# A change to a kernel

A Trainium2 kernel in raw Bass. Each change is traced through the code before it is run; then its result is given, and at the end why.

## The inputs

From the reference program:

~~~python
D_MODEL = 1024
BATCH = 1
SEQ = 512
DEPTH = 2
DEC_BATCH = 8
DEC_SEQ = 4
PAST_LEN = 2048
PAGE_SIZE = 128
N_GLA = (DEPTH + 1) // 2
N_MLA = DEPTH // 2
ALPHA = (2.0 * DEPTH) ** 0.25
BETA = (8.0 * DEPTH) ** -0.25
LN_EPS = 1e-5
RMS_EPS = 1e-6
NEG_INF = -1e30
GLA_HEADS = 4
GLA_DK = D_MODEL // 2 // GLA_HEADS
GLA_DV = D_MODEL // GLA_HEADS
GLA_GATE_RANK = 16
GLA_TAU = 16.0
GLA_CHUNK = 64
GLA_IN = 2 * GLA_HEADS * GLA_DK + 2 * GLA_HEADS * GLA_DV + GLA_GATE_RANK
MLA_HEADS = D_MODEL // 128
MLA_D_NOPE = 128
MLA_D_ROPE = 64
MLA_D_V = 128
MLA_Q_LORA = 3 * D_MODEL // 4
MLA_KV_LORA = D_MODEL // 4
MLA_IN = MLA_Q_LORA + MLA_KV_LORA + MLA_D_ROPE
ROPE_THETA = 10000.0
Q_BLOCK = 128
PEER_HEADS = 8
PEER_N_KEYS = 128
PEER_N_EXPERTS = PEER_N_KEYS ** 2
PEER_TOPK = 16
PEER_D_QUERY = 256
PEER_BLOCK = 128
kernel_name = 'hybrid_gla_mla_peer_step'
~~~

The reference program's inputs, by name, type and shape:

~~~text
x_prompt: float32 [1, 512, 1024]
x_sample: float32 [8, 4, 1024]
c_prompt: float32 [1, 1024]
c_sample: float32 [8, 1024]
cache_ckv: float32 [1, 160, 128, 256]
cache_krope: float32 [1, 160, 128, 64]
state_gla: float32 [1, 8, 4, 128, 256]
page_table: int32 [8, 16]
ada_w: float32 [2, 1024, 6144]
ada_b: float32 [2, 6144]
ln_g: float32 [2, 2, 1024]
ln_b: float32 [2, 2, 1024]
gla_w_in: float32 [1, 1024, 3088]
gla_w_g2: float32 [1, 16, 512]
gla_b_g: float32 [1, 512]
gla_norm_g: float32 [1, 256]
gla_w_o: float32 [1, 1024, 1024]
mla_w_in: float32 [1, 1024, 1088]
mla_g_q: float32 [1, 768]
mla_g_kv: float32 [1, 256]
mla_w_uq: float32 [1, 768, 1536]
mla_w_uk: float32 [1, 256, 8, 128]
mla_w_uv: float32 [1, 256, 8, 128]
mla_w_o: float32 [1, 1024, 1024]
peer_w_q: float32 [2, 1024, 2048]
peer_k1: float32 [2, 128, 128]
peer_k2: float32 [2, 128, 128]
peer_u: float32 [2, 16384, 1024]
peer_v: float32 [2, 16384, 1024]
~~~

## The kernel

This version passes the check below. Parts that the changes do not touch are left out, as marked.

~~~python
import numpy as np
import concourse.bass as bass
from concourse import mybir
from contextlib import ExitStack
F32 = mybir.dt.float32
F32R = mybir.dt.float32r
I32 = mybir.dt.int32
U32 = mybir.dt.uint32
ALU = mybir.AluOpType
ACT = mybir.ActivationFunctionType
AX = mybir.AxisListType.X
P = 128
D = 1024
KC = D // P
SEQ, DEC_B, DEC_T, PAST, PAGE = 512, 8, 4, 2048, 128
NS_TOK = DEC_B * DEC_T
N = SEQ + NS_TOK
HALF = N // 2
TILES = [(i, P) for i in range(SEQ // P)] + [(SEQ // P, NS_TOK)]
NT = len(TILES)
NSEQ = 1 + DEC_B
# ... lines 22 to 28 left out
PH, NK, TOPK = 8, 128, 16
TROWS, TCOLS = 4, 4
TCAND = TROWS * TOPK + (TOPK - TROWS) * TCOLS
RING = 8
SLOT = 1024
TPG = 4
NBLK = N // 32
OHB = 8
# ... lines 37 to 43 left out
DBLK = ND // 32
STREAM = 32
HEAD_TURNS, CLOSE_TURNS, IN_BUFS, OUT_BUFS = 70, 20, 2, 3
VEC_TURNS = HEAD_TURNS + CLOSE_TURNS
PE_TURNS = NK - VEC_TURNS
def const_layout():
    at, out = 0, {}
# ... lines 51 to 63 left out
    ps, js = p[:NS_TOK], j[:, :NS_TOK]
# ... lines 65 to 87 left out
        self.eng, self.sem, self.n = eng, sem, 0
# ... lines 89 to 98 left out
        self.sem, self.base = sem, base
    def __call__(self, n):
        return self.sem, n + self.base
class Ring:
    def __init__(self, buf, landed, used):
        self.buf, self.landed, self.used = buf, landed, used
        self.loaded = self.taken = 0
    def load(self, sp, src):
        n = self.loaded
        if n >= RING:
            sp.wait_ge(self.used, n - RING + 1)
        sp.dma_start(self.buf[:, n % RING, 0:src.shape[-1]], src).then_inc(self.landed[n % RING], 16)
        self.loaded = n + 1
    def load_loop(self, sp, srcs, first, count):
        base = self.loaded
        assert base >= RING or first >= 1
        with sp.Fori(first, count) as i:
            for j in range(RING):
                n = base + j
                sp.wait_ge(self.used, (i - first) * RING + (n - RING + 1))
                sp.dma_start(self.buf[:, n % RING, :], srcs(i, j)).then_inc(self.landed[n % RING], 16)
        self.loaded = base + (count - first) * RING
    def take(self, pe):
        n = self.taken
        pe.wait_ge(self.landed[n % RING], 16 * (n // RING + 1))
        self.taken = n + 1
# ... lines 125 to 127 left out
        self.buf, self.width, self.at = buf, width, 0
# ... lines 129 to 144 left out
def build(nc, d):
    ctx = ExitStack()
    with ctx:
        sb = lambda name, w, dt=F32: ctx.enter_context(nc.sbuf_tensor(name, [P, w], dt))
        sem = lambda name: ctx.enter_context(nc.semaphore(name))
        shared = {}
        turns_taken = sem("turns_taken")
        def alone(e):
            e.sem_inc(turns_taken, 1)
        def mark(name, per_use):
            handle, base = shared.get(name, (None, 0))
            handle = handle or sem(name)
            shared[name] = (handle, base + per_use)
            return Mark(handle, base)
        ring_buf = sb("ring", RING * SLOT)[:, :].rearrange("p (s c) -> p s c", c=SLOT)
# ... lines 160 to 162 left out
        modT = sb("modT", 2 * 4 * KC * NSEQ)[:, :].rearrange("p (l w k s) -> p l w k s", l=2, w=4, s=NSEQ)
# ... lines 164 to 171 left out
        arena_buf = sb("arena", arena_w)
        ps = ctx.enter_context(nc.psum_tensor("ps", [P, 8, 512], F32))
        picks = NK // TPG * ROWS
        top = arena_w - 3 * picks
# ... lines 176 to 181 left out
        K = {name: con[:, a:a + n] for name, (a, n) in lay.items()}
        ident = K["ident"]
        ring = Ring(ring_buf, [sem(f"slot{i}_landed") for i in range(RING)], sem("slots_used"))
        used = ring.used
        con_in, x_in, stage_over = sem("con_in"), sem("x_in"), sem("stage_over")
        dve_chain = Steps(nc.vector, sem("dve_step"))
        stages, plan = [], [0]
        def reserve(n):
            plan[0] += n
            return plan[0] - n
        def transpose(pe, out, in_):
            return pe.transpose(out, in_, ident[0:in_.shape[0], 0:in_.shape[0]])
        rows_made = sem("rows_made")
        rows_plan = [0]
        class RowProduct:
# ... lines 197 to 200 left out
            def tile(self, pe, t, src, bank, row=0):
                np_ = TILES[t][1]
                for s in range(4):
# ... lines 204 to 209 left out
                    if t == NT - 1:
                        mm.then_inc(used, 1)
                if t < NT - 1:
                    mm.then_inc(rows_made, 1)
            def quarter(self, pe, slots, src, bank, row, s):
# ... lines 215 to 219 left out
                mm.then_inc(used, 1)
# ... lines 221 to 224 left out
            def wait(self, e, g, t):
                if t < NT - 1:
                    e.wait_ge(rows_made, self.base + 4 * g + t + 1)
                else:
                    e.wait_ge(used, self.first_slot + 4 * (g + 1))
        class RowsOfU:
# ... lines 231 to 238 left out
            def here(self, e, b):
                e.wait_ge(*self.stored[b % OUT_BUFS](self.stores(b)))
            def all_here(self, e):
                for b in range(NK - OUT_BUFS, NK):
                    self.here(e, b)
            def buffers(self, b):
                if b < HEAD_TURNS and self.l == 0:
                    flat = x.rearrange("p t c -> p (t c)")
                    at = 0
                else:
                    flat, at = arena_buf, top - (IN_BUFS + OUT_BUFS) * D
                slot = lambda i: flat[:, at + i * D:at + (i + 1) * D]
# ... lines 251 to 256 left out
            def store(self, e, b):
# ... lines 258 to 265 left out
                else:
                    e.wait_ge(*self.copied(2 * (b - VEC_TURNS) + 2))
                    e.dma_start(u_rows.rearrange("(i n) f -> n i f", n=NK)[b], out).then_inc(self.stored[v].sem, 16)
            def step(self, e, b):
                if b >= IN_BUFS:
                    self.read(e, b - IN_BUFS)
                e.dma_start(self.buffers(b)[0], d["peer_uT"][self.l, b]).then_inc(self.landed[b % IN_BUFS].sem, 16)
# ... lines 273 to 282 left out
            def turn(self, e, a, b):
                for n in range(a, b):
                    got, out = self.buffers(n)
                    e.wait_ge(*self.landed[n % IN_BUFS](16 * (n // IN_BUFS + 1)))
# ... lines 287 to 290 left out
            def turn_on_pe(self, e, n, h):
                m = 2 * (n - VEC_TURNS) + h
                if h == 0:
                    e.wait_ge(*self.landed[n % IN_BUFS](16 * (n // IN_BUFS + 1)))
# ... lines 295 to 299 left out
            def copy_on_act(self, e, n, h):
                m = 2 * (n - VEC_TURNS) + h
                if h == 0:
                    self.here(e, n - OUT_BUFS)
                e.wait_ge(*self.seen(m + 1))
                o = self.buffers(n)[1].rearrange("p (a k r) -> p k a r", a=4, k=KC)[:, 4 * h:4 * h + 4]
                e.activation(o, ps[:, 3 + h, :].rearrange("p (k a r) -> p k a r", k=4, a=4), ACT.Copy).then_inc(self.copied.sem, 1)
        def pair(b):
# ... lines 308 to 377 stand in the diff
            xT_ps, hT_done, tmp_done = mark("xT_ps", KC + 1), mark("hT_done", KC), mark("hT_tmp", 2)
            shift, scale = modT[:, l, 2 * which], modT[:, l, 2 * which + 1]
            def sp(e):
                pass
            def pe(e):
                e.wait_ge(x_in, 16 * NT)
# ... lines 384 to 392 left out
            def act(e):
                for k in range(KC):
                    e.wait_ge(*xT_ps(k + 1))
                    e.activation(hT[:, k, 0:SEQ], ps[:, k % 4, :], ACT.Identity,
                                 bias=shift[:, k, 0:1], scale=scale[:, k, 0:1]).then_inc(hT_done.sem, 1)
            def dve(e):
# ... lines 399 to 404 left out
                e.tensor_tensor(o, tmp, spread(shift), ALU.add).then_inc(tmp_done.sem, 1)
            return sp, pe, act, dve, lambda e: None
        def stage_close(l, which, w_o=None, yT=None, turner=None):
# ... lines 408 to 415 left out
            rows_in, z_ready, var_ready, std_ready, coef_ready, x_std, x_gained = (mark(*s) for s in (
# ... lines 417 to 428 left out
            def pool(e):
                e.wait_ge(*rows_in(64))
# ... lines 431 to 453 left out
            def act(e):
                e.dma_start(gate[:, 0], d["mod"][0:1, y0:y0 + D].broadcast_to([P, D])).then_inc(rows_in.sem, 16)
                e.dma_start(gate[0:NS_TOK, 1], d["mod"][1:NSEQ, y0:y0 + D].unsqueeze(1).broadcast_to(
                    [DEC_B, DEC_T, D])).then_inc(rows_in.sem, 16)
                r = 2 * l + which
                e.dma_start(lng, d["ln_g"][r:r + 1, :].broadcast_to([P, D])).then_inc(rows_in.sem, 16)
                e.dma_start(lnb, d["ln_b"][r:r + 1, :].broadcast_to([P, D])).then_inc(rows_in.sem, 16)
# ... lines 461 to 466 left out
            def dve(e):
# ... lines 468 to 483 left out
                def statistics(t, np_):
# ... lines 485 to 489 left out
                    e.tensor_scalar(rstd[r, one], mv[r, t, 1:2], LN_EPS, None, ALU.add).then_inc(var_ready.sem, 1)
# ... lines 491 to 498 left out
                e.wait_ge(*rows_in(64))
                if w_o is None:
                    e.wait_ge(x_in, x_moved(l, 1))
                else:
                    if (l, which) == (0, 0):
                        e.wait_ge(x_in, 32 * NT)
# ... lines 505 to 519 left out
        def stage_gla(turner):
# ... lines 521 to 543 left out
            base = reserve(24)
# ... lines 545 to 547 left out
            first = lambda name, n: mark(name, n).sem
# ... lines 549 to 593 left out
            def pe(e):
                def head_product(m):
                    slot = ring.take(e)
# ... lines 597 to 709 left out
            def act(e):
# ... lines 711 to 736 left out
                for g in range(4):
                    for t, np_ in TILES:
                        vr.wait(e, g, t)
                        o = (vtok if g < 2 else rtok)[0:np_, t, (g % 2) * 512:(g % 2 + 1) * 512]
                        e.activation(o, ps[0:np_, bank_vr(g, t), :], ACT.Copy if g < 2 else ACT.Silu).then_inc(vr_done, 1)
                for t, np_ in TILES:
# ... lines 743 to 746 left out
                    e.activation(hT[:, :, cols(t, np_)], v[:, :, 0:np_], ACT.Copy).then_inc(oT_done, 1)
            def dve(e):
# ... lines 749 to 804 left out
                def statistics(t, np_):
# ... lines 806 to 813 left out
                    e.tensor_scalar(rstd[0:np_], mv[0:np_, :, 1], LN_EPS, None, ALU.add).then_inc(ovar, 1)
# ... lines 815 to 889 left out
        def stage_search(l, turner):
# ... lines 891 to 906 left out
            q_rows = RowProduct(4, reserve(16))
            ITEMS = [(g, t) for g in range(4) for t in range(4)] + [(3, 4)]
            NI = len(ITEMS)
            last = NI - 1
            QBANKS, SAMPLE_BANK = 2, 2
            bank_of = lambda n: n % QBANKS if n < last else SAMPLE_BANK
            UNITS = [(t, t * P, PH) for t in range(4)] + [(4, 4 * P, PH // SPREAD)]
            slots_at = lambda g, t: t * P + (2 * g * TOPK if t < 4 else 0)
            turns_upto = lambda n: VEC_TURNS + 2 * n + min(n, 4)
            turns_of = lambda n: range(turns_upto(n), turns_upto(n + 1))
# ... lines 917 to 923 stand in the diff
                for s in range(RING):
                    ring.load(e, d["peer_wq"][l, s])
                e.wait_ge(stage_over, 4 * (here - 1))
                for n, (g, t) in enumerate(ITEMS):
                    for b in turns_of(n):
                        turner.step(e, b)
                    if 3 <= n < 3 + RING:
                        ring.load(e, d["peer_wq"][l, RING + n - 3])
                for b in (NK - 2, NK - 1):
                    turner.store(e, b)
            def pool(e):
                e.dma_start(keyT, d["peer_keyT"][l]).then_inc(keys_in.sem, 16)
                for n in range(NI):
# ... lines 937 to 939 left out
                    for h in range(2):
                        e.tensor_tensor(ev[:, 0, h], ev[:, 0, h], step1[:, h].unsqueeze(1).broadcast_to(sh), ALU.mult)
                        ins = e.tensor_tensor(ev[:, 1, h], ev[:, 1, h], If[:, n % 2, 2 * h + 1].unsqueeze(1).broadcast_to(sh), ALU.mult)
                    ins.then_inc(eq_used.sem, 1)
            def pe(e):
                def queries(n):
# ... lines 946 to 948 left out
                    if n >= QBANKS:
                        e.wait_ge(*qn_done(n - QBANKS + 1))
# ... lines 951 to 962 left out
                for n in range(NI):
                    if n < last:
                        queries(n + 1)
                    e.wait_ge(*qn_done(n + 1))
                    if n:
                        e.wait_ge(*qT_done(n))
                    for j in range(4):
                        mm = transpose(e, ps[:, 5, j * P:(j + 1) * P], qn[:, n % 2, j * P:(j + 1) * P])
                    mm.then_inc(qT_ps.sem, 1)
                    e.wait_ge(*qT_done(n + 1))
# ... lines 973 to 988 left out
            def act(e):
# ... lines 990 to 993 left out
                def standardise(n):
                    v = n % 2
                    e.wait_ge(*qcoef(n + 1))
                    if n >= 2:
                        e.wait_ge(*qT_ps(n - 1))
# ... lines 999 to 1001 left out
                    ins.then_inc(qn_done.sem, 1)
                for n in range(NI):
                    deviation(n)
                    standardise(n)
                    e.wait_ge(*qT_ps(n + 1))
                    e.activation(qT[:, n % 2], ps[:, 5, :], ACT.Copy).then_inc(qT_done.sem, 1)
# ... lines 1008 to 1010 left out
                    e.activation(s1[:, n % 2], ps[:, 6 + n % 2, :], ACT.Copy).then_inc(sc_done.sem, 1)
# ... lines 1012 to 1018 left out
            def dve(e):
                S_ = dve_chain
                def variance(n, step, before):
# ... lines 1022 to 1033 left out
                    if n >= 2:
                        e.wait_ge(*qn_done(n - 1))
                    e.tensor_scalar(rstd[:, v], mv[:, v, :, 1], LN_EPS, None, ALU.add).then_inc(qvar.sem, 1)
# ... lines 1037 to 1055 left out
                def rank_sums(n, step):
                    at = slots_at(*ITEMS[n])
                    return top16(e, step, 2, lambda h: cand[:, h], lambda h: cand2[:, h],
                                 lambda h: G[:, at + h * TOPK:at + (h + 1) * TOPK], lambda h: Ju[:, h])
                def decode(n):
# ... lines 1061 to 1074 left out
                    rows = lambda h: e.tensor_tensor(ev[:, 0, h], place[:, h].unsqueeze(2).broadcast_to(sh),
# ... lines 1076 to 1085 left out
                def gather(n):
                    at = slots_at(*ITEMS[n])
# ... lines 1088 to 1092 left out
                at = None
                for step in range(3):
                    at = variance(0, step, at)
                coefficients(0)
                for n in range(last + 2):
# ... lines 1098 to 1116 left out
                    if keys:
                        S_.need(ka)
                        e.sem_inc(s1_used.sem, 1)
# ... lines 1120 to 1127 left out
                for t, at, heads in UNITS:
                    v = heads_of(G, at, heads)
                    e.tensor_tensor(heads_of(gd, at, heads), v, v[:, :, 0:1].broadcast_to([P, heads, TOPK]), ALU.subtract).then_inc(diff_done.sem, 1)
                for t, at, heads in UNITS:
# ... lines 1132 to 1135 left out
                    e.tensor_tensor(heads_of(G, at, heads), v, total.unsqueeze(2).broadcast_to([P, heads, TOPK]), ALU.mult).then_inc(gates_done.sem, 1)
# ... lines 1137 to 1139 left out
                for at, j, n in ((PICK * P, 0, TPG), (4 * P, TPG, 1)):
                    w = slice(at, at + n * turns)
                    of = lambda a: a[:, w].rearrange("p (c j) -> p c j", j=n)
                    e.scalar_tensor_tensor(out=to(pick_u)[:, :, j:j + n], in0=of(E1), scalar=float(NK), in1=of(E2), op0=ALU.mult, op1=ALU.add)
                    S_(e.tensor_scalar(gd[:, w], E1[:, w], float(l * NK), float(NK), ALU.add, ALU.mult))
                    e.tensor_tensor(to(pick_v)[:, :, j:j + n], of(gd), of(E2), ALU.add)
# ... lines 1146 to 1149 left out
        def top16(e, step, n, src, rest, val, idx):
            for j in range(n):
                if step == 0:
                    ins = e.max(val(j)[:, 0:8], src(j))
                elif step == 1:
                    e.max_index(idx(j)[:, 0:8], val(j)[:, 0:8], src(j))
                    ins = e.match_replace(rest(j), val(j)[:, 0:8], src(j), -3.0e38)
                elif step == 2:
                    ins = e.max(val(j)[:, 8:16], rest(j))
# ... lines 1159 to 1171 stand in the diff
            def over_blocks(e, body):
                with e.Fori(0, NBLK // 2) as i:
# ... lines 1174 to 1179 stand in the diff
                        if q % 2:
                            e.wait_ge(*oh1_done(i * 8 + (4 * u + q // 2 + 1)))
                        if q % 2 or q == 0:
# ... lines 1183 to 1193 stand in the diff
                    e.wait_ge(*cur_done(i * 2 + (u + 1)))
                    for q in range(1, 8, 2):
                        g = i * 16 + (8 * u + q)
                        e.wait_ge(*oh_read(g + 1))
                        alone(e)
                        for k in range(4):
                            c = 4 * q + k
# ... lines 1201 to 1207 stand in the diff
                    e.tensor_copy(cur[:, u], slotT[:, :, bass.ds(b * 32, 32)]).then_inc(cur_done.sem, 1)
                    e.wait_ge(*cur_done(b + 1))
                    for q in range(8):
                        g = i * 16 + (8 * u + q)
                        e.wait_ge(*oh_read(g + 1))
                        if q % 2 == 0:
                            for w, oh in enumerate((oh1, oh2) if q else (oh1,)):
                                sh = [P, 4, NK]
                                ins = e.tensor_tensor(oh[:, q % OHB], K["iota"].unsqueeze(1).broadcast_to(sh),
                                                      cur[:, u, w, 4 * q:4 * q + 4].unsqueeze(2).broadcast_to(sh), ALU.is_equal)
                        if q % 2 or q == 0:
                            for k in range(4):
                                c = 4 * q + k
                                ins = e.tensor_scalar(oh2[:, q % OHB, k], K["iota"], cur[:, u, 1, c:c + 1], cur[:, u, 2, c:c + 1],
# ... lines 1222 to 1228 stand in the diff
                def body(i, u):
                    e.wait_ge(*stored[u](i * 16 + 16))
                    def gating(q):
                        e.wait_ge(*oh2_done(i * 16 + (8 * u + q + 1)))
                        for k in range(4):
                            c = 4 * q + k
                            ins = e.activation(oh2[:, q % OHB, k], oh2[:, q % OHB, k], ACT.Copy, scale=cur[:, u, 2, c:c + 1])
                        ins.then_inc(gated_done.sem, 1)
                    gating(2)
                    for q in range(8):
                        if q in (0, 2):
                            gating(q + 4)
# ... lines 1241 to 1247 stand in the diff
                for u in range(2):
# ... lines 1249 to 1257 stand in the diff
            Y = A(KC, ND)
            y_sample = A(D)
            gel = [Y[:, 0], Y[:, 1], A(ND), A(ND)]
            gt = [x.rearrange("p t c -> p (t c)")[:, v * DBLK * P:(v + 1) * DBLK * P].rearrange("p (b n) -> p b n", n=P) for v in range(2)]
            assert 2 * DBLK * P <= 3 * D
            xrow = A(2, D)
            v_rows_buf = A(TPG, D)
# ... lines 1265 to 1267 left out
            u_got = [flat[:, j * D:(j + 1) * D] for j in range(TPG)] + [x[:, 3]]
# ... lines 1269 to 1272 left out
            turns = NK // TPG
            base = reserve(turns * RING)
# ... lines 1275 to 1284 left out
            def sp(e):
                def turn(i, first=False):
                    for j in range(RING):
                        n, tt = base + j, j % TPG
                        if first:
                            e.wait_ge(used, n - RING + 1)
# ... lines 1291 to 1293 left out
                        src = d["peer_uT"][l, bass.ds(t, 1)].rearrange("a p c -> (a p) c") if j < TPG else d["peer_v"][l][:, bass.ds(t * D, D)]
                        e.dma_start(ring_buf[:, n % RING, :], src).then_inc(ring.landed[n % RING], 16)
# ... lines 1296 to 1299 left out
                e.wait_ge(x_in, x_moved(l, 0))
                e.wait_ge(*g_mul(n_slots))
                for i, np_ in TILES:
# ... lines 1303 to 1306 left out
                    e.dma_start(x[0:np_, i], x_kept[i * P:i * P + np_]).then_inc(x_in, 16)
            def pe(e):
# ... lines 1309 to 1317 left out
                def output(t):
# ... lines 1319 to 1321 left out
                    for m in range(KC):
                        if m >= KEPT:
                            e.wait_ge(*y_read(t * (KC - KEPT) + (m - KEPT + 1)))
                        rows = slice(m * P, (m + 1) * P)
# ... lines 1326 to 1335 left out
                e.sem_inc(y_ps.sem, 1)
# ... lines 1337 to 1358 left out
            def act(e):
                def hi_part(t, j):
                    n, tt = base + j, j % TPG
                    e.wait_ge(ring.landed[n % RING], t * 16 + 16 * (n // RING + 1))
                    if j < TPG:
                        e.activation(uR[:, tt % 2, 0], ring_buf[:, n % RING, :], ACT.Copy).then_inc(u_hi.sem, 1)
                    else:
                        e.activation(vR[:, tt, 0], ring_buf[:, n % RING, :], ACT.Copy).then_inc(v_hi.sem, 1)
# ... lines 1367 to 1371 left out
                def a_hi(t, tt):
                    e.wait_ge(*g_mul(t * TPG + (tt + 1)))
                    e.activation(aR[:, 0, tt], gel[tt], ACT.Copy).then_inc(a_hi_done.sem, 1)
                def gates(t, v):
                    src = d["G"][0:DBLK].rearrange("b p c -> p b c")[:, :, bass.ds(t * (TPG * 32), TPG * 32)]
                    e.dma_start(gt[v], src).then_inc(g_in[v].sem, 16)
# ... lines 1378 to 1406 left out
                e.sem_inc(h_read.sem, 2)
                e.wait_ge(x_in, x_moved(l, 0))
# ... lines 1409 to 1411 left out
                e.activation(o, hT[:, :, SEQ:N].unsqueeze(2).broadcast_to([P, KC, SPREAD, NS_TOK]), ACT.Copy).then_inc(h_split.sem, 1)
                e.activation(hR[:, 0], hT[:, :, 0:ND], ACT.Copy).then_inc(h_split.sem, 1)
# ... lines 1414 to 1423 left out
            def pool(e):
                def fetch(rows, at, to, here, s):
                    e.indirect_dma_start(to, None, rows, bass.IndirectOffsetOnAxis(at[:, s:s + 1].bitcast(U32), 0)).then_inc(here.sem, 16)
# ... lines 1427 to 1437 left out
                e.wait_ge(x_in, x_moved(l, 0))
# ... lines 1439 to 1561 left out
        def stage_latent(turner):
# ... lines 1563 to 1581 left out
            base = reserve(9)
            lat_rows = RowProduct(2, base)
            rows_in, ss_done, raw_done = sem("mla_rows_in"), sem("sumsq_done"), sem("raw_done")
# ... lines 1585 to 1606 left out
            def pe(e):
# ... lines 1608 to 1612 left out
                slot = ring.take(e)
# ... lines 1614 to 1688 left out
            qn_done, ql_ps, ql_done, rp_done = sem("qnope_done"), sem("qlat_ps"), sem("qlat_done"), sem("qrope_done")
# ... lines 1690 to 1706 left out
            def pe2(e):
# ... lines 1708 to 1741 left out
                for h in range(MH):
                    slot = ring.take(e)
# ... lines 1744 to 1803 left out
            def dve2(e):
                S_ = dve_chain
                def rope_pair(hp):
# ... lines 1807 to 1811 left out
                    src = pair(5)
# ... lines 1813 to 1890 left out
            def fetch(e, reg, b, to, src, landed):
                for q in range(NPAGE):
# ... lines 1893 to 1895 left out
                    e.dma_start(to[:, b % 2, q], src[bass.ds(pg, 1)].rearrange("a p n -> (a p) n")).then_inc(landed[b % 2], 16)
# ... lines 1897 to 1914 left out
            def pe3(e):
# ... lines 1916 to 1927 left out
                def values(b):
# ... lines 1929 to 1938 left out
                    for j in range(GPAGES):
                        for w in range(PGROUPS):
                            mm = e.matmul(ps[rows_of(w), 4 + b % 2, 0:KVL], prT[:, b % 2, j * P + NS_TOK * w:j * P + NS_TOK * (w + 1)],
                                          vals[:, b % 2, GPAGES * w + j], start=(j == 0), stop=(j == GPAGES - 1),
                                          skip_group_check=True)
# ... lines 1944 to 1979 left out
            def act3(e):
# ... lines 1981 to 1983 left out
                e.activation(lat_own[0:NS_TOK].rearrange("p b c -> p (b c)"), ps[0:NS_TOK, 2:6, :].rearrange("p b n -> p (b n)"),
                             ACT.Copy).then_inc(s_exp, 1)
# ... lines 1986 to 1993 left out
            def dve3(e):
# ... lines 1995 to 2043 left out
                e.tensor_tensor(own_f[r], ident[r, 0:NS_TOK].unsqueeze(1).broadcast_to(sh), fg[r, PGROUPS].unsqueeze(2).broadcast_to(sh),
# ... lines 2045 to 2047 left out
                e.tensor_tensor(fold_f, K["fold"].unsqueeze(1).broadcast_to(sh), back.unsqueeze(2).broadcast_to(sh), ALU.mult).then_inc(side_dve, 1)
                e.wait_ge(side_pe, LATENTS)
                v = ps[:, 6, :].rearrange("p (c b h t) -> p c h b t", c=2, b=DEC_B, h=MH)
                for c in range(2):
                    ins = e.tensor_copy(olS[:, c].rearrange("p h (b t) -> p h b t", t=DEC_T), v[:, c])
                ins.then_inc(side_dve, 1)
                e.wait_ge(*u_ps(1))
                e.tensor_copy(hT[:, :, SEQ:N], ps[:, 0, 0:MH * 32].rearrange("p (h n) -> p h n", h=MH)).then_inc(u_done.sem, 1)
            page_stage = [len(stages)]
            stages.append((sp3, pe3, act3, dve3, pool3))
# ... lines 2058 to 2064 stand in the diff
        stages.append(stage_modulate(0, 0))
        rows0 = RowsOfU(0)
        stages.append(stage_gla(rows0))
        stages.append(stage_close(0, 0, w_o="gla_wo", turner=rows0))
        peer(0, rows0)
        stages.append(stage_modulate(1, 0))
        rows1 = RowsOfU(1)
        stage_latent(rows1)
        stages.append(stage_close(1, 0, w_o="mla_wo", turner=rows1))
        peer(1, rows1)
        y_out = mark("gate_rows_in", 16 * NT)
        def store(e):
            for t, np_ in TILES:
                e.dma_start(d["o_y"][t * P:t * P + np_], x[0:np_, t]).then_inc(y_out.sem, 16)
            e.wait_ge(*y_out(16 * NT))
        stages.append((lambda e: None, lambda e: None, store, lambda e: None, lambda e: None))
# ... lines 2081 to 2103 left out
def kernel(x_prompt, x_sample, c_prompt, c_sample, cache_ckv, cache_krope, state_gla, page_table, ada_w, ada_b,
# ... lines 2105 to 2111 left out
    def rows(w):
# ... lines 2113 to 2157 left out
    d["mod"] = nc.dram_tensor("mod_rows", (NSEQ, 12 * D), F32, kind="Internal").ap()
    d["G"] = nc.dram_tensor("gates_dense", (NBLK, P, NK * 32), F32, kind="Internal").ap()
# ... lines 2160 to 2173 left out
~~~

## The check

Each version is built for the chip and then run in the instruction-level simulator with its race detector on. The run must end, and the outputs must be finite and agree with the reference within bounds. A version can fail by a data race, a semaphore race, a deadlock, NaN or inf, wrong values, a read of memory that it has not written, or a refusal by the build. The simulator fills memory that was never written with NaN and refuses most reads of bytes that still belong to an earlier tile.

## Change 1, to the kernel above

~~~diff
--- before.py
+++ after.py
@@ -308,70 +308,100 @@
             return ps[:, b:b + 2, 0:HALF]
         def halves(a):
             return a.rearrange("p (h n) -> p h n", h=2)
+        CGROUPS = 4
+        KSTEPS = KC // CGROUPS
+        rows_of_cgroup = lambda j: slice(NS_TOK * j, NS_TOK * (j + 1))
+        def ada_partial(pe, bank, cond, slot_of, h, step, last_use):
+            for j in range(CGROUPS):
+                k = CGROUPS * step + j
+                mm = pe.matmul(ps[rows_of_cgroup(j), bank, :], cond[:, k], slot_of(k)[:, h * 512:(h + 1) * 512],
+                               start=(step == 0), stop=(step == KSTEPS - 1), skip_group_check=True)
+                if last_use:
+                    mm.then_inc(used, 1)
+            return mm
         def stage_ada():
             A = Arena(arena_buf, arena_w)
-            G6 = 12
+            G6 = 6
             rows, bias = A(G6 * D), A(G6 * D)
             cT = A(KC, NSEQ)
-            condT = A(KC, NSEQ)
+            cond = A(KC, NS_TOK)
+            parts = A(2, D)
             base = reserve(G6 * RING)
-            c_in, bias_in, cond_ready = mark("u_turn_in0", 16).sem, sem("ada_bias_in"), mark("u_copied", 1).sem
+            c_in, bias_in, cond_ready = mark("u_turn_in0", 16).sem, mark("ada_bias_io", 32).sem, mark("u_copied", 2).sem
             row_done, rows_saved = sem("mod_row_done"), bias_in
-            colT_ps, colT_done = mark("u_turn_ps", 2).sem, mark("u_turned", 4).sem
+            colT_ps, colT_done = mark("u_turn_ps", 1).sem, mark("u_turned", 2).sem
+            parts_done, rows_ps = mark("q_var__ada_parts", G6), mark("qT_ps__ada_rows_ps", G6)
             def sp(e):
                 e.dma_start(con[:, :], d["con"][:, 0:ncon]).then_inc(con_in, 16)
                 e.dma_start(cT, d["cT"]).then_inc(c_in, 16)
-                for j in range(RING):
-                    ring.load(e, d["ada_w"][j])
-                for t, np_ in TILES:
-                    e.dma_start(x[0:np_, t, :], d["x"][t * P:t * P + np_, :]).then_inc(x_in, 16)
-                ring.load_loop(e, lambda i, j: d["ada_w"][i * RING + j], 1, G6)
+                for n in range(G6 * RING):
+                    ring.load(e, d["ada_w"][n])
+                    if n == RING - 1:
+                        for t, np_ in TILES:
+                            e.dma_start(x[0:np_, t, :], d["x"][t * P:t * P + np_, :]).then_inc(x_in, 16)
             def pool(e):
-                e.dma_start(bias[0:NSEQ], d["ada_b"].broadcast_to([NSEQ, G6 * D])).then_inc(bias_in, 16)
-                e.wait_ge(row_done, G6 + 2)
-                e.dma_start(d["mod"], rows[0:NSEQ]).then_inc(rows_saved, 16)
+                e.dma_start(bias[0:NSEQ], d["ada_b"][:, 0:G6 * D].broadcast_to([NSEQ, G6 * D])).then_inc(bias_in, 16)
+                e.wait_ge(row_done, G6)
+                e.dma_start(d["mod"][:, 0:G6 * D], rows[0:NSEQ]).then_inc(rows_saved, 16)
                 e.wait_ge(rows_saved, 32)
             def act(e):
                 e.wait_ge(c_in, 16)
-                e.activation(condT, cT, ACT.Silu).then_inc(cond_ready, 1)
+                e.wait_ge(cond_ready, 1)
+                e.activation(cond[:, :, 0:NSEQ], cT, ACT.Silu).then_inc(cond_ready, 1)
             def pe(e):
-                e.wait_ge(cond_ready, 1)
-                with e.Fori(0, G6 // 2) as i:
-                    for u in range(2):
-                        e.wait_ge(row_done, i * 2 + (u + 1))
-                        for k in range(KC):
-                            n = u * RING + k
-                            e.wait_ge(ring.landed[k], i * 32 + 16 * (u + 1))
-                            for h in range(2):
-                                mm = e.matmul(ps[0:NSEQ, 2 * u + h, :], condT[:, k, :],
-                                              ring_buf[:, k, h * 512:(h + 1) * 512], start=(k == 0), stop=(k == KC - 1))
-                            mm.then_inc(used, 1)
+                def fold(n):
+                    e.wait_ge(*parts_done(n + 1))
+                    if n >= 2:
+                        e.wait_ge(row_done, n - 1)
+                    for h in range(2):
+                        mm = e.matmul(ps[0:NS_TOK, 4 + 2 * (n % 2) + h, :], K["fold"], parts[:, n % 2, h * 512:(h + 1) * 512], start=True, stop=True)
+                    mm.then_inc(rows_ps.sem, 1)
+                e.wait_ge(cond_ready, 2)
+                e.wait_ge(con_in, 16)
+                for n in range(G6):
+                    if n >= 2:
+                        e.wait_ge(*parts_done(n - 1))
+                    for step in range(KSTEPS):
+                        for k in range(CGROUPS * step, CGROUPS * (step + 1)):
+                            e.wait_ge(ring.landed[k], 16 * (n + 1))
+                        for h in range(2):
+                            mm = ada_partial(e, 2 * (n % 2) + h, cond, lambda k: ring_buf[:, k], h, step, h == 1)
+                    if n:
+                        fold(n - 1)
+                fold(G6 - 1)
                 ring.taken = G6 * RING
-                e.wait_ge(row_done, G6 + 2)
-                e.wait_ge(con_in, 16)
-                for l in range(2):
-                    for w, q in enumerate((0, 1, 3, 4)):
-                        for k in range(KC):
-                            o = (w * KC + k) * NSEQ
-                            src = (l * 6 + q) * D + k * P
-                            mm = transpose(e, ps[:, 4 + l, o:o + NSEQ], rows[0:NSEQ, src:src + P])
-                    mm.then_inc(colT_ps, 1)
+                e.wait_ge(row_done, G6)
+                for w, q in enumerate((0, 1, 3, 4)):
+                    for k in range(KC):
+                        o = (w * KC + k) * NSEQ
+                        mm = transpose(e, ps[:, 0, o:o + NSEQ], rows[0:NSEQ, q * D + k * P:q * D + (k + 1) * P])
+                mm.then_inc(colT_ps, 1)
             def dve(e):
+                e.memset(cond, 0.0).then_inc(cond_ready, 1)
                 e.wait_ge(bias_in, 16)
-                e.sem_inc(row_done, 2)
-                with e.Fori(0, G6 // 2) as i:
-                    for u in range(2):
-                        e.wait_ge(used, i * 16 + 8 * (u + 1))
-                        o = bass.ds((i * 2 + u) * D, D)
-                        e.tensor_tensor(rows[0:NSEQ, o], ps[0:NSEQ, 2 * u:2 * u + 2, :].rearrange("p a b -> p (a b)"),
-                                        bias[0:NSEQ, o], ALU.add).then_inc(row_done, 1)
-                for l in range(2):
-                    e.wait_ge(colT_ps, l + 1)
-                    v = ps[:, 4 + l, 0:4 * KC * NSEQ].rearrange("p (w r) -> p w r", w=4)
-                    o = modT[:, l].rearrange("p w k s -> p w (k s)")
-                    e.tensor_copy(o[:, 0:4:2], v[:, 0:4:2]).then_inc(colT_done, 1)
-                    e.tensor_scalar(o[:, 1:4:2], v[:, 1:4:2], 1.0, None, ALU.add).then_inc(colT_done, 1)
+                def row_out(n):
+                    e.wait_ge(*rows_ps(n + 1))
+                    o = slice(n * D, (n + 1) * D)
+                    b = 4 + 2 * (n % 2)
+                    e.tensor_tensor(rows[0:NSEQ, o], ps[0:NSEQ, b:b + 2, :].rearrange("p a b -> p (a b)"),
+                                    bias[0:NSEQ, o], ALU.add).then_inc(row_done, 1)
+                for n in range(G6):
+                    e.wait_ge(used, base + RING * (n + 1))
+                    if n >= 2:
+                        e.wait_ge(*rows_ps(n - 1))
+                    b = 2 * (n % 2)
+                    e.tensor_copy(parts[:, n % 2], ps[:, b:b + 2, :].rearrange("p a b -> p (a b)")).then_inc(parts_done.sem, 1)
+                    if n:
+                        row_out(n - 1)
+                row_out(G6 - 1)
+                columns_out(e, 0, 0, colT_ps, 1, colT_done)
             return sp, pe, act, dve, pool
+        def columns_out(e, l, bank, ready, n, done):
+            e.wait_ge(ready, n)
+            v = ps[:, bank, 0:4 * KC * NSEQ].rearrange("p (w r) -> p w r", w=4)
+            o = modT[:, l].rearrange("p w k s -> p w (k s)")
+            e.tensor_copy(o[:, 0:4:2], v[:, 0:4:2]).then_inc(done, 1)
+            e.tensor_scalar(o[:, 1:4:2], v[:, 1:4:2], 1.0, None, ALU.add).then_inc(done, 1)
         def stage_modulate(l, which):
             A = Arena(arena_buf, arena_w)
             tmp = A(KC, DEC_B, DEC_T)
@@ -917,7 +947,7 @@
             assert A.at <= top - (IN_BUFS + OUT_BUFS) * D and turns_upto(NI) == NK
             keys_in, slot_ps, slot_done = mark("keys_in", 16), mark("slot_ps", 1), mark("slotT_done", 2)
             qvar, qstd, qcoef, qn_done, qT_ps, qT_done, sc_ps, sc_done, s1_used, eq_done, eq_used, top_done = (mark(s, NI) for s in (
-                "q_var", "q_std", "q_coef", "qn_done", "qT_ps", "qT_done", "score_ps", "score_done", "scores_ranked",
+                "q_var__ada_parts", "q_std", "q_coef__ada_biased", "qn_done", "qT_ps__ada_rows_ps", "qT_done__ada_rows", "score_ps__ada_parts_ps", "score_done", "scores_ranked",
                 "place_onehot", "place_times_key", "top_done"))
             diff_done, gexp_done, gates_done = (mark(s, NT) for s in ("gate_diff", "gate_exp", "gates_done"))
             def sp(e):
@@ -1159,13 +1189,28 @@
                 else:
                     ins = e.max_index(idx(j)[:, 8:16], val(j)[:, 8:16], rest(j))
             return ins
-        def stage_gates(l):
+        def stage_gates(l, turner):
             A = Arena(arena_buf, arena_w)
             slotT = A(3, N)
             NBLK = DBLK
             cur = A(2, 3, 32)
             oh1, oh2 = A(OHB, 4, NK), A(OHB, 4, NK)
             gb = A(2, NK * 32)
+            ada = l == 0
+            if ada:
+                G6 = NBLK // 2
+                cT, cond = A(KC, NSEQ), A(KC, NS_TOK)
+                parts = A(2, 512)
+                rows = A(G6 * D)
+                assert A.at <= top - (IN_BUFS + OUT_BUFS) * D
+                bias = A(G6 * D)
+                used_base, ring_base = reserve(G6 * RING), [0]
+                c_in, rows_io, bias_in, cond_ready = mark("u_turn_in0", 16), mark("ada_bias_io", 16), mark("gate_rows_in", 16), mark("u_copied", 2)
+                colT_ps, colT_done, biased = mark("u_turn_ps", 1), mark("u_turned", 2), mark("q_coef__ada_biased", 2)
+                parts_ps, parts_done, rows_ps, rows_done = mark("score_ps__ada_parts_ps", G6), mark("q_var__ada_parts", 2 * G6), mark("qT_ps__ada_rows_ps", 2 * G6), mark("qT_done__ada_rows", 2 * G6 + 2)
+            GBANKS = 6 if ada else 8
+            bank_of = lambda u, q: (8 * u + q) % GBANKS
+            since = lambda u, q: 8 if not ada else 6 if 8 * u + q >= GBANKS or 8 * u + q in (4, 5) else 4
             cur_done, oh1_done, oh2_done, oh_read, g_out, gated_done = (mark(*s) for s in (
                 ("slot_cur", NBLK), ("onehot1", 4 * NBLK), ("onehot2", 8 * NBLK), ("onehots_read", 8 * NBLK + OHB), ("G_copied", 8 * NBLK + 8), ("onehot2_gated", 3 * NBLK)))
             stored = [mark(f"G_stored{i}", 16 * ((NBLK + 1 - i) // 2 + 1)) for i in range(2)]
@@ -1174,6 +1219,28 @@
                     for u in range(2):
                         body(i, u)
             def pe(e):
+                def modulation(i, u, q):
+                    slot = lambda k: ring_buf[:, (ring_base[0] + k) % RING]
+                    if u == 0 and q < 2 * KSTEPS:
+                        h, step = divmod(q, KSTEPS)
+                        if q == 0:
+                            e.wait_ge(*rows_done(i * 2 + 2))
+                        if h == 0:
+                            for k in range(CGROUPS * step, CGROUPS * (step + 1)):
+                                n = ring_base[0] + k
+                                e.wait_ge(ring.landed[n % RING], i * 16 + 16 * (n // RING + 1))
+                        mm = ada_partial(e, 6 + h, cond, slot, h, step, h == 1)
+                        if h == 0 and step == KSTEPS - 1:
+                            mm.then_inc(parts_ps.sem, 1)
+                    if u == 1 and q in (3, 5):
+                        h = (q - 3) // 2
+                        e.wait_ge(*parts_done(i * 2 + (h + 1)))
+                        o = ps[0:NS_TOK, 6 + h, :]
+                        e.matmul(o, K["fold"], parts[:, h], start=True, stop=True).then_inc(rows_ps.sem, 1)
+                if ada:
+                    ring_base[0] = ring.taken
+                    e.sem_inc(rows_done.sem, 2)
+                    e.wait_ge(*cond_ready(2))
                 def body(i, u):
                     for q in range(8):
                         g = i * 16 + (8 * u + q)
@@ -1183,11 +1250,21 @@
                             e.wait_ge(*oh2_done(g + 1))
                         else:
                             e.wait_ge(*gated_done(i * 6 + (3 * u + q // 2)))
-                        e.wait_ge(*g_out(g + 1))
+                        e.wait_ge(*g_out(g + (9 - since(u, q))))
                         for k in range(4):
-                            mm = e.matmul(ps[:, q, k * NK:(k + 1) * NK], oh1[:, q % OHB, k], oh2[:, q % OHB, k], start=True, stop=True)
+                            mm = e.matmul(ps[:, bank_of(u, q), k * NK:(k + 1) * NK], oh1[:, q % OHB, k], oh2[:, q % OHB, k], start=True, stop=True)
                         mm.then_inc(oh_read.sem, 1)
+                        if ada:
+                            modulation(i, u, q)
                 over_blocks(e, body)
+                if ada:
+                    ring.taken += G6 * RING
+                    e.wait_ge(*biased(2))
+                    for w, m in enumerate((0, 1, 3, 4)):
+                        for k in range(KC):
+                            o = (w * KC + k) * NSEQ
+                            mm = transpose(e, ps[:, 6, o:o + NSEQ], rows[0:NSEQ, m * D + k * P:m * D + (k + 1) * P])
+                    mm.then_inc(colT_ps.sem, 1)
             def pool(e):
                 e.sem_inc(oh_read.sem, OHB)
                 def body(i, u):
@@ -1201,7 +1278,13 @@
                             ins = e.tensor_scalar(oh1[:, q % OHB, k], K["iota"], cur[:, u, 0, c:c + 1], None, ALU.is_equal)
                         ins.then_inc(oh1_done.sem, 1)
                 over_blocks(e, body)
+                if ada:
+                    e.wait_ge(*biased(2))
+                    e.dma_start(d["mod"][:, G6 * D:], rows[0:NSEQ]).then_inc(rows_io.sem, 16)
+                    e.wait_ge(*rows_io(16))
             def dve(e):
+                if ada:
+                    e.memset(cond, 0.0).then_inc(cond_ready.sem, 1)
                 e.wait_ge(*oh_read(OHB))
                 def body(i, u):
                     b = i * 2 + u
@@ -1222,7 +1305,18 @@
                                                       ALU.is_equal, ALU.mult)
                         ins.then_inc(oh2_done.sem, 1)
                 over_blocks(e, body)
+                if ada:
+                    e.wait_ge(*bias_in(16))
+                    for a, b in ((0, G6 - 1), (G6 - 1, G6)):
+                        e.wait_ge(*rows_done(2 * b + 2))
+                        w = slice(a * D, b * D)
+                        e.tensor_tensor(rows[0:NSEQ, w], rows[0:NSEQ, w], bias[0:NSEQ, w], ALU.add).then_inc(biased.sem, 1)
+                    columns_out(e, 1, 6, *colT_ps(1), colT_done.sem)
             def act(e):
+                if ada:
+                    e.wait_ge(*c_in(16))
+                    e.wait_ge(*cond_ready(1))
+                    e.activation(cond[:, :, 0:NSEQ], cT, ACT.Silu).then_inc(cond_ready.sem, 1)
                 e.sem_inc(g_out.sem, 8)
                 for u in range(2):
                     e.sem_inc(stored[u].sem, 16)
@@ -1241,7 +1335,18 @@
                         g = i * 16 + (8 * u + q)
                         e.wait_ge(*oh_read(g + 1 + OHB))
                         o = gb[:, u].rearrange("p (i n) -> p n i", n=32)[:, 4 * q:4 * q + 4]
-                        e.activation(o, ps[:, q, :].rearrange("p (n i) -> p n i", n=4), ACT.Copy).then_inc(g_out.sem, 1)
+                        e.activation(o, ps[:, bank_of(u, q), :].rearrange("p (n i) -> p n i", n=4), ACT.Copy).then_inc(g_out.sem, 1)
+                        if ada and u == 0 and q in (3, 5):
+                            h = (q - 3) // 2
+                            if h:
+                                e.wait_ge(used, i * RING + (used_base + RING))
+                            else:
+                                e.wait_ge(*parts_ps(i + 1))
+                            e.activation(parts[:, h], ps[:, 6 + h, :], ACT.Copy).then_inc(parts_done.sem, 1)
+                        if ada and u == 1 and q in (5, 7):
+                            h = (q - 5) // 2
+                            e.wait_ge(*rows_ps(i * 2 + (h + 1)))
+                            e.activation(rows[0:NSEQ, bass.ds(i * D + h * 512, 512)], ps[0:NSEQ, 6 + h, :], ACT.Copy).then_inc(rows_done.sem, 1)
                     e.wait_ge(*g_out(i * 16 + (8 * u + 16)))
                     e.dma_start(d["G"][bass.ds(i * 2 + u, 1)].rearrange("b p c -> (b p) c"), gb[:, u]).then_inc(stored[u].sem, 16)
                 over_blocks(e, body)
@@ -1249,9 +1354,29 @@
                     e.wait_ge(*stored[u](16 * (1 + (NBLK + 1 - u) // 2)))
             here = len(stages)
             def sp(e):
+                def rows_in(i):
+                    for j in range(RING):
+                        n = ring_n + j
+                        e.wait_ge(used, i * RING + (n - RING + 1))
+                        src = d["ada_w"][bass.ds((i + G6) * RING + j, 1)].rearrange("a p c -> (a p) c")
+                        e.dma_start(ring_buf[:, n % RING, :], src).then_inc(ring.landed[n % RING], 16)
+                if ada:
+                    ring_n = ring.loaded
+                    ring.loaded += G6 * RING
+                    for j in range(RING):
+                        n = ring_n + j
+                        e.wait_ge(used, n - RING + 1)
+                        e.dma_start(ring_buf[:, n % RING, :], d["ada_w"][G6 * RING + j]).then_inc(ring.landed[n % RING], 16)
                 e.wait_ge(stage_over, 4 * here)
+                if ada:
+                    e.dma_start(cT, d["cT"]).then_inc(c_in.sem, 16)
                 for i, np_ in TILES:
                     e.dma_start(x_kept[i * P:i * P + np_], x[0:np_, i]).then_inc(x_in, 16)
+                if ada:
+                    turner.all_here(e)
+                    e.dma_start(bias[0:NSEQ], d["ada_b"][:, G6 * D:].broadcast_to([NSEQ, G6 * D])).then_inc(bias_in.sem, 16)
+                    with e.Fori(1, G6) as i:
+                        rows_in(i)
             return sp, pe, act, dve, pool
         def stage_experts(l, turner):
             A = Arena(arena_buf, pick_exp_w)
@@ -2058,7 +2183,7 @@
         def peer(l, turner):
             stages.append(stage_modulate(l, 1))
             stages.append(stage_search(l, turner))
-            stages.append(stage_gates(l))
+            stages.append(stage_gates(l, turner))
             stages.append(stage_experts(l, turner))
             stages.append(stage_close(l, 1, yT=Arena(arena_buf, arena_w)(KC, ND)))
         stages.append(stage_ada())
~~~

### Trace

1. The hunks in order.
 - `stage_ada`: 12 row groups become 6. It gains `cond` (KC×32), `parts` (2×D), banks 0-3 for quadrant partials and 4-7 for folded rows. The column transposes move to bank 0 for l=0 only. Semaphores become shared marks.
 - `columns_out` is new and writes `modT[:, l]`.
 - `stage_search`: four marks are renamed.
 - `stage_gates(l, turner)`: for l=0 it gains `cT, cond, parts, rows, bias`, 48 ring slots, banks 6 and 7, gates on six banks with `bank_of` and `since`, and new waits on every engine.
 - `peer` passes `turner`.

2. Sizes. `d["ada_b"][:, G6 * D:]` must be 6·D wide, so `G6 = NBLK // 2` must be 6 and DBLK 12. The printed `assert 2 * DBLK * P <= 3 * D` gives 3072 <= 3072 at 12. The ND line is left out, but 12 fits. Weight index `(i + G6) * RING + j` ends at (5+6)·8+7 = 95, the last of 96.

3. Are the partial products right? `ada_partial` writes partitions 32j..32j+31 with k = 4·step+j, start at step 0, stop at step 1. The four starts in one bank fall in four quadrants, and the Trainium skill's PSUM page limits what a first matmul clears to the bank × the quadrants it writes, so no group clears another. The stationary operand is [128, 32]; columns 9..31 are zero from `e.memset(cond, 0.0)`, and ACT writes 0:9 only after `cond_ready` 1. All 128 partitions are therefore finite before the full-height read. Multiplying by `K["fold"]` sums quadrants if fold[p, m] is p%32==m; its definition is left out, and the latent stage uses it beside `rows_of(w)` groups of 32. Its load is covered by `e.wait_ge(con_in, 16)`.

4. `stage_ada` pipeline.
 - n=0: PE fills banks 0,1; the h=1 matmuls give `used` 8. DVE waits base+8, copies to `parts[:,0]`, `parts_done` 1.
 - n=1: banks 2,3, then `fold(0)` waits `parts_done` 1 and writes banks 4,5.
 - n=2: PE waits `parts_done(1)`, so banks 0,1 have been read. DVE waits `rows_ps(1)`, so `parts[:,0]` has been read by fold 0. `fold(2)` waits `row_done` 1, so banks 4,5 are free.
 - n=5: the same, then `fold(5)`, and `row_out(5)` brings `row_done` to 6.
 Could DVE and PE wait on each other? DVE at n needs PE's partials of trip n, fold n-2, issued in PE's trip n-1, and for `row_out(n-1)` fold n-1, issued in PE's trip n after its partials; PE at n needs parts n-2 for its partials, and for fold n-1 it needs parts n-1 and `row_done` n-2. None of these points forward. The transposes use bank 0 after `row_done` 6, long after its last read. The old `sem_inc(row_done, 2)` goes together with the +2 in its waits.

5. Ring in `stage_ada`. `ring.load` for n>=8 waits `used` n-7. Each slot gives one increment at its h=1 matmul, its last reader, 48 in all, equal to `reserve(48)` and `ring.taken`. The Trainium skill's TensorE page says matmuls finish in program order, so an increment on a later one covers earlier reads.

6. Six gate banks. Index s=8u+q uses bank s%6. In the previous trip, indices 12..15 used banks 0..3, so s=0..3 has distance 4; s=4,5 last had a user at 10,11, distance 10, with a stricter 6 chosen; s>=6 has distance 6. The wait `g_out(g + 9 - since)` with 8 seeded means copy g-since is done. g=0: 5, met. g=5: 8, met. g=6: 9, copy 0. g=16: 21, copy 12. g=20: 23, copy 14, which follows copy 10 on ACT. All banks are covered. For l=1 it gives g+1 and bank q, as before.

7. Banks 6 and 7 in trip i. u=0: q=0,1 fill bank 6 (`parts_ps` i+1), q=2,3 fill bank 7 with `used`. ACT after q=3 copies bank 6, and after q=5 waits `used` i·8+base+8 and copies bank 7. u=1: PE q=3 waits `parts_done` 2i+1 and folds over bank 6; q=5 does bank 7 after 2i+2. ACT after q=5 and q=7 writes `rows`. Next trip's q=0 waits `rows_done(2i+4)`: two seeded plus 2(i+1), exactly all rows so far. At i=0 the wait is 2, from PE's own seed. Final value is 14, the mark's 2·6+2. `parts` is rewritten only after ACT has passed `rows_ps` for the old contents.

8. A cycle? ACT at u=0 q=3 needs PE's q=1, whose gates need copies at most up to index -3. ACT at u=1 q=7 needs PE's q=5 fold, which needs ACT's u=0 q=5. PE at q=7, u=1 needs copy index 9. `gating(q + 4)` needs DVE, which needs PE's reads in the previous block; ACT has already finished that block's copies. Every edge goes backwards.

9. Ring in the gates stage. `rows_in` waits i·8+n-7 for absolute slot n+8i; PE waits landed i·16+16·(n//8+1). Both counters advance by 48, and `used_base` is reserved between search and experts. First slots are prefetched under `used` n-7. These agree.

10. Shared marks. `cond_ready` gets one from DVE and one from ACT, ordered by `cond_ready(1)`. `parts_ps` gets 6, `parts_done` 12, `rows_ps` 12, `biased` 2, `c_in` 16, `rows_io` 16, `bias_in` 16; all match their declared use. `u_copied` may rise in DVE while SP, outside `stage_over`, still has a search wait on it. Does that let another increment meet it? ACT's increments had reached that value before ACT ended search, so DVE's comes later, provided the runner (left out) holds stages by `stage_over`.

11. Arena. Words: slotT 1632, cur 192, one-hots 8192, gb 8192, cT 72, cond 256, parts 1024, rows 6144: 25704. The assert keeps these under the turner buffers. `bias` runs to 31848 and can cover those buffers; `turner.all_here(e)` closes the outstanding stores first. Could it cross `top` into the picks? The assert leaves only 5·D for a 6·D buffer, so it guarantees top >= 30824, not 31848. `arena_w` is left out, so this cannot be settled; it stays the main doubt.

12. Tail. DVE waits `rows_done` 12 then 14, adds bias, `biased` 2. PE then transposes rows m·D (l=1) into bank 6, last read by ACT before 14. Pool writes the second half of `mod` and waits. The l=0 closes read columns below 6·D, already written; l=1 readers come later. Operands are legal: ACT and DVE read PSUM, Pool does only DMA.

13. Weighing. No printed line gives a fault. The riskiest access is the `bias` load over turner buffers, closed by `turner.all_here(e)`, with its upper end unproved. Second is bank reuse at g=16, closed by `g_out(21)`. The forecast is a pass.

Verdict before the run: it passes the check (chance of passing: 77 in 100).

### Result

The version passed the check.

## Why change 1 passed

A near version failed with a data race:

~~~text
RaceCondition: Single-core race (core 0)
WRITE(arena) without proper synchronization with prior op READ(arena) that updates u_stored0 to 2128, but this WRITE only waited on u_stored0 >= 2112. The prior op is SDMA packets on HWDGE queue of SP (qSPDynamicHW) engines 0,1,2,3,4,5,6,7,8,9,10,11,12,13,14,15 (#632 on engine 0).
Prior Instruction I-1031 :  SP DMACopy wait:S[u_copied]>=76 out=[dt.float32@u_rows_set+129024:[[131072, 128], [1, 1024]]] in=[dt.float32@arena_set+30808:[[34360, 128], [1, 1024]]] queue=qSPDynamicHW mode=Copy oob_is_err=True cce_op=AluOpType.bypass single_packet=False ant_dge_precooked=True  update:S[u_stored0]+=16
[cut]
~~~

From that version to this one (the hunks that bear on the fault; one other is left out):

~~~diff
--- before.py
+++ after.py
@@ -1190,5 +1190,5 @@
                     ins = e.max_index(idx(j)[:, 8:16], val(j)[:, 8:16], rest(j))
             return ins
-        def stage_gates(l):
+        def stage_gates(l, turner):
             A = Arena(arena_buf, arena_w)
             slotT = A(3, N)
@@ -1200,9 +1200,11 @@
             if ada:
                 G6 = NBLK // 2
-                rows, bias = A(G6 * D), A(G6 * D)
                 cT, cond = A(KC, NSEQ), A(KC, NS_TOK)
                 parts = A(2, 512)
+                rows = A(G6 * D)
+                assert A.at <= top - (IN_BUFS + OUT_BUFS) * D
+                bias = A(G6 * D)
                 used_base, ring_base = reserve(G6 * RING), [0]
-                c_in, rows_io, cond_ready = mark("u_turn_in0", 16), mark("ada_bias_io", 32), mark("u_copied", 2)
+                c_in, rows_io, bias_in, cond_ready = mark("u_turn_in0", 16), mark("ada_bias_io", 16), mark("gate_rows_in", 16), mark("u_copied", 2)
                 colT_ps, colT_done, biased = mark("u_turn_ps", 1), mark("u_turned", 2), mark("q_coef__ada_biased", 2)
                 parts_ps, parts_done, rows_ps, rows_done = mark("score_ps__ada_parts_ps", G6), mark("q_var__ada_parts", 2 * G6), mark("qT_ps__ada_rows_ps", 2 * G6), mark("qT_done__ada_rows", 2 * G6 + 2)
@@ -1265,6 +1267,4 @@
                     mm.then_inc(colT_ps.sem, 1)
             def pool(e):
-                if ada:
-                    e.dma_start(bias[0:NSEQ], d["ada_b"][:, G6 * D:].broadcast_to([NSEQ, G6 * D])).then_inc(rows_io.sem, 16)
                 e.sem_inc(oh_read.sem, OHB)
                 def body(i, u):
@@ -1307,5 +1307,5 @@
                 over_blocks(e, body)
                 if ada:
-                    e.wait_ge(*rows_io(16))
+                    e.wait_ge(*bias_in(16))
                     for a, b in ((0, G6 - 1), (G6 - 1, G6)):
                         e.wait_ge(*rows_done(2 * b + 2))
@@ -1374,4 +1374,6 @@
                     e.dma_start(x_kept[i * P:i * P + np_], x[0:np_, i]).then_inc(x_in, 16)
                 if ada:
+                    turner.all_here(e)
+                    e.dma_start(bias[0:NSEQ], d["ada_b"][:, G6 * D:].broadcast_to([NSEQ, G6 * D])).then_inc(bias_in.sem, 16)
                     with e.Fori(1, G6) as i:
                         rows_in(i)
@@ -2182,5 +2184,5 @@
             stages.append(stage_modulate(l, 1))
             stages.append(stage_search(l, turner))
-            stages.append(stage_gates(l))
+            stages.append(stage_gates(l, turner))
             stages.append(stage_experts(l, turner))
             stages.append(stage_close(l, 1, yT=Arena(arena_buf, arena_w)(KC, ND)))
~~~

The easiest break is the gates stage's new arena use beside the last stores of the search stage. SP issues `turner.store(e, b)` for 126 and 127 last, and `stage_over` orders the compute engines, not those DMAs.

In the near version `rows` and `bias` came first, so by the printed sizes `cond` spanned words 30568 to 30823 and `parts` 30824 to 31847. The message's prior op, I-1031, reads 1024 words of `arena` from 30808 and raises `u_stored0` to 2128, while the write waited only for 2112. The writer is cut off; likely it fills `cond` or `parts`, since only those overlap.

Now `cT`, `cond`, `parts` and `rows` end at 25704, and `assert A.at <= top - (IN_BUFS + OUT_BUFS) * D` keeps them below the buffers. Only `bias` (25704 to 31847) reaches them. Its load moved from Pool to SP, behind `turner.all_here(e)`, which waits for the last three stores, and DVE reads it after `bias_in(16)`.

The deciding rule is in the message and on the DMA page: a transfer's full completion count (here 2128) shows that it has finished with its bytes, and a lower count of that semaphore (here 2112) does not.

On a chip. No chip run of this version is shown, and a pass in the simulator leaves that open.

The trace in hindsight. The forecast was right. Step 11 decided it: it placed `bias` over the turner buffers and closed the stores with `turner.all_here(e)`.

Its doubt about picks is settled by the message: the arena row is 34360 words, and row 126's store reads from 30808. The `ROWS` line is left out, but of the five buffer places only the third gives `top` as the row less three times a whole number of picks: 160 picks and `top` 33880, above 31848.

Step 1 miscounts the renamed marks in `stage_search`: the diff renames five (`q_var`, `q_coef`, `qT_ps`, `qT_done`, `score_ps`), not four. No conclusion depended on that count.

Step 12 is false in "Pool does only DMA": Pool's body in `stage_gates` also runs `e.tensor_scalar` into `oh1`. No conclusion depended on it.

Steps 3 (`K["fold"]`), 10 (the stage runner), 2 (DBLK as 12) and 12 (the columns the closes read) rested on left-out lines. The pass agrees with them but does not show each.

To carry over. When a stage gains arena buffers, compute their end against regions that an earlier stage's DMAs still read, and find the wait on those DMAs' completion semaphores before the first write, because a stage barrier of compute engines need not cover them.
